# A change to a kernel

A Trainium2 kernel in Tile for eight cores. Each change is traced through the code before it is run; then its result is given, and at the end why.

## The inputs

From the reference program:

~~~python
D_MODEL = 1024
BATCH = 1
SEQ = 512
DEPTH = 2
N_MIXERS = 2
N_SSD_LAYERS = (DEPTH + 1) // 2
N_DSA_LAYERS = DEPTH // 2
EPS = 1e-6
SSD_EXPAND = 2
SSD_D_INNER = SSD_EXPAND * D_MODEL
SSD_HEAD_DIM = 64
SSD_HEADS = SSD_D_INNER // SSD_HEAD_DIM
SSD_GROUPS = 8
SSD_HEADS_PER_GROUP = SSD_HEADS // SSD_GROUPS
SSD_STATE = 128
SSD_CONV = 4
SSD_CHUNK = 128
SSD_GN = SSD_GROUPS * SSD_STATE
SSD_CONV_DIM = SSD_D_INNER + 2 * SSD_GN
SSD_PROJ = SSD_D_INNER + SSD_CONV_DIM + SSD_HEADS
ATT_HEADS = 16
ATT_KV_HEADS = 4
ATT_Q_PER_KV = ATT_HEADS // ATT_KV_HEADS
ATT_HEAD_DIM = 64
IDX_HEADS = 8
IDX_HEAD_DIM = 64
TOPK_MAX = 256
Q_BLOCK = 128
DSA_Q_END = ATT_HEADS * ATT_HEAD_DIM
DSA_K_END = DSA_Q_END + ATT_KV_HEADS * ATT_HEAD_DIM
DSA_V_END = DSA_K_END + ATT_KV_HEADS * ATT_HEAD_DIM
DSA_QI_END = DSA_V_END + IDX_HEADS * IDX_HEAD_DIM
DSA_KI_END = DSA_QI_END + IDX_HEAD_DIM
DSA_PROJ = DSA_KI_END + IDX_HEADS
MOE_GROUPS = 4
MOE_EXPERTS_PER_GROUP = 4
MOE_TOPK = 2
~~~

The reference program's inputs, by name, type and shape, before any split over the cores:

~~~text
x: bfloat16 [1, 512, 1024]
c: bfloat16 [1, 1024]
ada_w: bfloat16 [2, 1024, 6144]
ada_b: bfloat16 [2, 6144]
norm_mix: bfloat16 [2, 1024]
norm_ffn: bfloat16 [2, 1024]
ssd_w_in: bfloat16 [1, 1024, 6176]
ssd_conv_w: bfloat16 [1, 4, 4096]
ssd_conv_b: bfloat16 [1, 4096]
ssd_dt_bias: bfloat16 [1, 32]
ssd_a_log: bfloat16 [1, 32]
ssd_d: bfloat16 [1, 32]
ssd_norm: bfloat16 [1, 2048]
ssd_w_out: bfloat16 [1, 2048, 1024]
dsa_w_in: bfloat16 [1, 1024, 2120]
dsa_q_norm: bfloat16 [1, 64]
dsa_k_norm: bfloat16 [1, 64]
dsa_w_out: bfloat16 [1, 1024, 1024]
moe_w_group: bfloat16 [2, 1024, 4]
moe_b_group: bfloat16 [2, 4]
moe_w_expert: bfloat16 [2, 1024, 16]
moe_b_expert: bfloat16 [2, 16]
moe_w1: bfloat16 [2, 16, 1024, 256]
moe_w3: bfloat16 [2, 16, 1024, 256]
moe_w2: bfloat16 [2, 16, 256, 1024]
~~~

## The kernel

This version passes the check below.

~~~python
import concourse.bass as bass
from concourse import mybir
from concourse.masks import make_identity
F32 = mybir.dt.float32
BF = mybir.dt.bfloat16
F16 = mybir.dt.float16
I32 = mybir.dt.int32
AF = mybir.ActivationFunctionType
ALU = mybir.AluOpType
AX = mybir.AxisListType
G8 = [list(range(8))]
EPS = 1e-6
NEG = -1e30
def input_shard_spec():
    e8 = ("core_a", "core_b", "hbm")
    return {
        "ada_w": (None, None, e8),
        "ada_b": (None, e8),
        "moe_w1": (None, e8, None, None),
        "moe_w3": (None, e8, None, None),
        "moe_w2": (None, e8, None, None),
    }
def kernel(tc, ins, outs):
    nc = tc.nc
    V, S, PE, GP, SY = nc.vector, nc.scalar, nc.tensor, nc.gpsimd, nc.sync
    out = outs[0]
    pid = nc.partition_id()
    def mm(o, l, r, start, stop):
        PE.matmul(o, l, r, start=start, stop=stop)
    def gather(dst, src, pat, sink=None):
        with tc.collective(replica_groups=G8, shared_outs=[d for d in dst], sems=1) as cc:
            tot = 0
            for d, s, p in zip(dst, src, pat):
                kind, p = p
                tot += cc.remote_dma_broadcast_einops(d, s, remote_sem=cc.sems[0], sizes={"a": 16} if "(c a)" in p else None, **{kind: p})
            cc.wait_inc(cc.sems[0], tot, acquire=[d for d in dst])
    from contextlib import ExitStack
    with ExitStack() as es:
        cst = es.enter_context(tc.sbuf_pool(name="cst", bufs=1))
        ps = es.enter_context(tc.psum_pool(name="ps", bufs=8))
        def bank(shape, dt=F32):
            return ps.tile(shape, dt, name="bank", tag="bank")
        identf = cst.tile([128, 128], F32, name="identf")
        make_identity(nc, identf[:])
        identb = cst.tile([128, 128], BF, name="identb")
        V.tensor_copy(identb[:], identf[:])
        ones = cst.tile([128, 128], F32, name="ones")
        V.memset(ones[:], 1.0)
        blk = cst.tile([128, 128], F32, name="blk")
        V.memset(blk[:], 0.0)
        V.memset(blk[0:64, 0:64], 1.0)
        V.memset(blk[64:128, 64:128], 1.0)
        mhalf = cst.tile([128, 1], F32, name="mhalf")
        V.memset(mhalf[:], -0.5)
        one2 = cst.tile([1, 2], BF, name="one2")
        V.memset(one2[:], 0.0)
        V.memset(one2[:, 0:1], 1.0)
        oner = cst.tile([1, 64], BF, name="oner")
        V.memset(oner[:], 1.0)
        sel = cst.tile([4, 512], F32, name="sel")
        GP.memset(sel[:], 1.0)
        GP.affine_select(out=sel[:], in_=sel[:], pattern=[[1, 512]], compare_op=ALU.is_ge, fill=0.0, base=0, channel_multiplier=-128)
        GP.affine_select(out=sel[:], in_=sel[:], pattern=[[-1, 512]], compare_op=ALU.is_ge, fill=0.0, base=127, channel_multiplier=128)
        e64 = cst.tile([4, 256], F32, name="e64")
        GP.memset(e64[:], 1.0)
        GP.affine_select(out=e64[:], in_=e64[:], pattern=[[1, 256]], compare_op=ALU.is_ge, fill=0.0, base=0, channel_multiplier=-64)
        GP.affine_select(out=e64[:], in_=e64[:], pattern=[[-1, 256]], compare_op=ALU.is_ge, fill=0.0, base=63, channel_multiplier=64)
        tri = cst.tile([128, 128], F32, name="tri")
        GP.memset(tri[:], 1.0)
        GP.affine_select(out=tri[:], in_=tri[:], pattern=[[1, 128]], compare_op=ALU.is_ge, fill=0.0, base=0, channel_multiplier=-1)
        dsel = cst.tile([128, 128], F32, name="dsel")
        V.tensor_add(dsel[:, 0:64], identf[:, 0:64], identf[:, 64:128])
        V.tensor_copy(dsel[:, 64:128], dsel[:, 0:64])
        maskb = cst.tile([128, 512], F32, name="maskb")
        x0T = cst.tile([128, 8, 64], F32, name="x0T")
        x1T = cst.tile([128, 8, 64], F32, name="x1T")
        modA = [cst.tile([128, 8, 6], F32, name=f"modA{i}") for i in range(2)]
        vT = cst.tile([128, 40], F32, name="vT")
        aM = [cst.tile([128, 8], F32, name=f"aM{i}") for i in range(4)]
        wr = [cst.tile([128, 8, 20], BF, name=f"wr{i}") for i in range(2)]
        br = [cst.tile([1, 20], BF, name=f"br{i}") for i in range(2)]
        qn = cst.tile([128, 2], F32, name="qn")
        wp = es.enter_context(tc.sbuf_pool(name="wp", bufs=1))
        w1 = wp.tile([128, 2, 8, 256], BF, name="w1")
        w3 = wp.tile([128, 2, 8, 256], BF, name="w3")
        w2 = wp.tile([128, 2, 2, 1024], BF, name="w2")
        def load_moe(i):
            for e in range(2):
                SY.dma_start(out=w1[:, e], in_=ins["moe_w1"][i, e].rearrange("(k p) f -> p k f", p=128))
                SY.dma_start(out=w3[:, e], in_=ins["moe_w3"][i, e].rearrange("(k p) f -> p k f", p=128))
            for e in range(2):
                SY.dma_start(out=w2[:, e], in_=ins["moe_w2"][i, e].rearrange("(f p) d -> p f d", p=128))
        def mod(i, j):
            return modA[i][:].rearrange("p r j -> p (r j)")[:, 8 * j:8 * j + 8]
        def norm_stats(pool, x, n, scale, ones_ap):
            pass
        pAg = tc.sbuf_pool(name="pA", bufs=1)
        pA = pAg.__enter__()
        t = lambda shape, dt, name, **k: pA.tile(shape, dt, name=name, **k)
        vrow = t([40, 128], BF, "vrow")
        SY.dma_start(out=vrow[0:8, :], in_=ins["c"][0].rearrange("(k p) -> k p", p=128))
        for i in range(2):
            SY.dma_start(out=vrow[8 + 8 * i:16 + 8 * i, :], in_=ins["norm_mix"][i].rearrange("(k p) -> k p", p=128))
            SY.dma_start(out=vrow[24 + 8 * i:32 + 8 * i, :], in_=ins["norm_ffn"][i].rearrange("(k p) -> k p", p=128))
        adaw = [t([128, 8, 768], BF, f"adaw{i}", tag="adaw") for i in range(2)]
        adab = [t([1, 768], BF, f"adab{i}") for i in range(2)]
        for i in range(2):
            SY.dma_start(out=adab[i][:], in_=ins["ada_b"][i:i + 1, :])
        def load_ada(i):
            for h in range(2):
                SY.dma_start(out=adaw[i][:, 4 * h:4 * h + 4], in_=ins["ada_w"][i].rearrange("(k p) n -> p k n", p=128)[:, 4 * h:4 * h + 4])
        load_ada(0)
        x_sb = t([128, 4, 1024], BF, "x_sb", tag="xsb")
        SY.dma_start(out=x_sb[:], in_=ins["x"][0].rearrange("(c p) d -> p c d", p=128))
        xo = t([64, 1024], BF, "xo")
        for c in range(4):
            SY.dma_start(out=xo[16 * c:16 * c + 16, :], in_=ins["x"][0, bass.ds(pid * 16 + 128 * c, 16), :])
        wi = t([128, 8, 772], BF, "wi")
        win = ins["ssd_w_in"][0].rearrange("(k p) n -> p k n", p=128)
        SY.dma_start(out=wi[:, :, 768:772], in_=win[:, :, bass.ds(pid * 4 + 6144, 4)])
        SY.dma_start(out=wi[:, :, 512:640], in_=win[:, :, bass.ds(pid * 128 + 4096, 128)])
        SY.dma_start(out=wi[:, :, 640:768], in_=win[:, :, bass.ds(pid * 128 + 5120, 128)])
        SY.dma_start(out=wi[:, :, 256:512], in_=win[:, :, bass.ds(pid * 256 + 2048, 256)])
        SY.dma_start(out=wi[:, :, 0:256], in_=win[:, :, bass.ds(pid * 256, 256)])
        crow = t([22, 128], BF, "crow")
        for tt, (base, w) in enumerate([(0, 256), (128, 256), (2048, 128), (3072, 128)]):
            SY.dma_start(out=crow[4 * tt:4 * tt + 4, :], in_=ins["ssd_conv_w"][0, :, bass.ds(pid * w + base, 128)])
            SY.dma_start(out=crow[16 + tt:17 + tt, :], in_=ins["ssd_conv_b"][0:1, bass.ds(pid * w + base, 128)])
        SY.dma_start(out=crow[20:22, :], in_=ins["ssd_norm"][0, bass.ds(pid * 256, 256)].rearrange("(t c) -> t c", c=128))
        h4 = t([4, 3], BF, "h4")
        for q, nm in enumerate(["ssd_dt_bias", "ssd_a_log", "ssd_d"]):
            SY.dma_start(out=h4[:, q:q + 1], in_=ins[nm][0, bass.ds(pid * 4, 4)].rearrange("(t c) -> t c", c=1))
        for i in range(2):
            SY.dma_start(out=wr[i][:, :, 0:4], in_=ins["moe_w_group"][i].rearrange("(k p) n -> p k n", p=128))
            SY.dma_start(out=wr[i][:, :, 4:20], in_=ins["moe_w_expert"][i].rearrange("(k p) n -> p k n", p=128))
            SY.dma_start(out=br[i][:, 0:4], in_=ins["moe_b_group"][i:i + 1, :])
            SY.dma_start(out=br[i][:, 4:20], in_=ins["moe_b_expert"][i:i + 1, :])
        qnb = t([128, 2], BF, "qnb")
        for b in range(2):
            SY.dma_start(out=qnb[64 * b:64 * b + 64, 0:1], in_=ins["dsa_q_norm"][0].rearrange("(t c) -> t c", c=1))
            SY.dma_start(out=qnb[64 * b:64 * b + 64, 1:2], in_=ins["dsa_k_norm"][0].rearrange("(t c) -> t c", c=1))
        wout = t([128, 16, 1024], BF, "wout")
        for q in range(4):
            SY.dma_start(out=wout[:, 4 * q:4 * q + 4], in_=ins["ssd_w_out"][0].rearrange("(k p) n -> p k n", p=128)[:, 4 * q:4 * q + 4])
        load_moe(0)
        load_ada(1)
        tp = bank([128, 512], BF)
        PE.transpose(tp[:, 0:40], vrow[:], identb[0:40, 0:40])
        V.tensor_copy(vT[:], tp[:, 0:40])
        tp = bank([128, 512], BF)
        PE.transpose(tp[:, 0:22], crow[:], identb[0:22, 0:22])
        cT = t([128, 22], F32, "cT")
        V.tensor_copy(cT[:], tp[:, 0:22])
        V.tensor_copy(qn[:], qnb[:])
        h4f = t([4, 3], F32, "h4f")
        V.tensor_copy(h4f[:], h4[:])
        dk = bank([128, 2])
        for q in range(2):
            mm(dk[:, q:q + 1], e64[:, 128 * q:128 * q + 128], h4f[:, 2:3], True, True)
        dskip = t([128, 2], F32, "dskip")
        V.tensor_copy(dskip[:], dk[:])
        cond = t([128, 8], F32, "cond")
        S.activation(cond[:], vT[:, 0:8], AF.Silu)
        chl = t([128, 8, 2], BF, "chl")
        V.tensor_copy(chl[:, :, 0], cond[:])
        V.tensor_sub(chl[:, :, 1], cond[:], chl[:, :, 0])
        def ada(i):
            p = bank([128, 6, 2])
            for j in range(6):
                for k in range(8):
                    mm(p[:, j, :], adaw[i][:, k, 128 * j:128 * j + 128], chl[:, k, :], k == 0, False)
                mm(p[:, j, :], adab[i][:, 128 * j:128 * j + 128], one2[:], False, True)
            m = cst.tile([128, 6], F32, name=f"mloc{i}")
            V.tensor_reduce(m[:], p[:], axis=AX.X, op=ALU.add)
            gather([modA[i][:]], [m[:]], [("repeat", "R p f -> S p R f")])
            V.scalar_tensor_tensor(aM[2 * i][:], mod(i, 1), 1.0, vT[:, 8 + 8 * i:16 + 8 * i], ALU.add, ALU.mult)
            V.scalar_tensor_tensor(aM[2 * i + 1][:], mod(i, 4), 1.0, vT[:, 24 + 8 * i:32 + 8 * i], ALU.add, ALU.mult)
        ada(0)
        ss = t([128, 4], F32, "ss")
        junk = t([128, 1024], BF, "junk")
        for c in range(4):
            S.activation(junk[:], x_sb[:, c, :], AF.Square, accum_out=ss[:, c:c + 1])
        V.tensor_scalar(ss[:], ss[:], 1.0 / 1024, EPS, ALU.mult, ALU.add)
        rs = t([128, 4], F32, "rs")
        GP.tensor_tensor(rs[:], ss[:], mhalf[:].to_broadcast([128, 4]), ALU.pow)
        rbp = bank([128, 512])
        for c in range(4):
            dg = t([128, 128], F32, "dg", bufs=2)
            V.tensor_scalar(dg[:], identf[:], rs[:, c:c + 1], None, ALU.mult)
            mm(rbp[:, 128 * c:128 * c + 128], ones[:], dg[:], True, True)
        rb = t([128, 512], F32, "rb")
        V.tensor_copy(rb[:], rbp[:])
        hh = t([128, 8, 2, 512], BF, "hh")
        xr = [t([128, 4, 512], F32, f"xr{q}", tag=f"xr{q}") for q in range(2)]
        for k in range(8):
            tp = bank([128, 512], BF)
            for c in range(4):
                PE.transpose(tp[:, 128 * c:128 * c + 128], x_sb[:, c, 128 * k:128 * k + 128], identb[:])
            V.tensor_mul(xr[k // 4][:, k % 4, :], tp[:], rb[:])
        tp = bank([128, 512], BF)
        for k in range(8):
            PE.transpose(tp[:, 64 * k:64 * k + 64], xo[:, 128 * k:128 * k + 128], identb[0:64, 0:64])
        V.tensor_copy(x0T[:].rearrange("p k t -> p (k t)"), tp[:])
        for k in range(8):
            h32 = t([128, 512], F32, "h32", bufs=2)
            V.tensor_scalar(h32[:], xr[k // 4][:, k % 4, :], aM[0][:, k:k + 1], mod(0, 0)[:, k:k + 1], ALU.mult, ALU.add)
            S.copy(hh[:, k, 0, :], h32[:])
            GP.tensor_sub(hh[:, k, 1, :], h32[:], hh[:, k, 0, :])
        def proj(c0, w):
            p = bank([128, 512])
            for k in range(8):
                for q in range(2):
                    mm(p[0:w, :], wi[:, k, c0:c0 + w], hh[:, k, q, :], k == 0 and q == 0, k == 7 and q == 1)
            return p
        pdt = proj(768, 4)
        dtT = t([4, 512], F32, "dtT")
        S.activation(dtT[:], pdt[0:4, :], AF.Softplus, bias=h4f[:, 0:1])
        nA = t([4, 1], F32, "nA")
        S.activation(nA[:], h4f[:, 1:2], AF.Exp)
        dA = t([4, 512], F32, "dA")
        V.tensor_scalar(dA[:], dtT[:], nA[:, 0:1], -1.0, ALU.mult, ALU.mult)
        Acs = t([4, 512], F32, "Acs")
        for c in range(4):
            V.tensor_tensor_scan(Acs[:, 128 * c:128 * c + 128], ones[0:4, :], dA[:, 128 * c:128 * c + 128], 0.0, ALU.mult, ALU.add)
        tcp = bank([128, 2, 4, 4])
        for c in range(4):
            PE.transpose(tcp[:, 0, c, :], dtT[:, 128 * c:128 * c + 128], identf[0:4, 0:4])
            PE.transpose(tcp[:, 1, c, :], Acs[:, 128 * c:128 * c + 128], identf[0:4, 0:4])
        cols = t([128, 2, 4, 4], F32, "cols")
        V.tensor_copy(cols[:], tcp[:])
        Abc = t([128, 4, 512], F32, "Abc", tag="xsb")
        expA = t([128, 4, 512], F32, "expA", tag="xr0")
        for j in range(4):
            p = bank([128, 512])
            mm(p[:], sel[:, 128 * j:128 * j + 128], Acs[:], True, True)
            V.tensor_copy(Abc[:, j, :], p[:])
            S.activation(expA[:, j, :], p[:], AF.Exp)
        decE = t([128, 4, 4], F32, "decE")
        V.tensor_sub(decE[:], Abc[:].rearrange("p j (c l) -> p c j l", l=128)[:, :, :, 127], cols[:, 1])
        S.activation(decE[:], decE[:], AF.Exp)
        Dm = t([128, 4, 4, 128], F32, "Dm", tag="xr1")
        for c in range(4):
            for j in range(4):
                V.tensor_scalar(Dm[:, c, j, :], Abc[:, j, 128 * c:128 * c + 128], cols[:, 1, c, j:j + 1], 0.0, ALU.subtract, ALU.min)
            S.activation(Dm[:, c], Dm[:, c], AF.Exp)
        def conv(tt, c0, dst):
            p = proj(c0, 128)
            u = t([128, 515], F32, "u", bufs=2)
            V.memset(u[:, 0:3], 0.0)
            S.copy(u[:, 3:515], p[:])
            acc = t([128, 512], F32, "acc", bufs=2)
            V.tensor_scalar(acc[:], u[:, 0:512], cT[:, 4 * tt:4 * tt + 1], cT[:, 16 + tt:17 + tt], ALU.mult, ALU.add)
            for j in range(1, 4):
                V.scalar_tensor_tensor(acc[:], u[:, j:j + 512], cT[:, 4 * tt + j:4 * tt + j + 1], acc[:], ALU.mult, ALU.add)
            S.activation(dst, acc[:], AF.Silu)
        BT = t([128, 512], F32, "BT")
        CT = t([128, 512], F32, "CT")
        xs = t([128, 2, 512], F32, "xs")
        conv(2, 512, BT[:])
        conv(3, 640, CT[:])
        conv(0, 256, xs[:, 0, :])
        conv(1, 384, xs[:, 1, :])
        sz = t([128, 2, 512], F32, "sz")
        for q in range(2):
            p = proj(128 * q, 128)
            S.activation(sz[:, q, :], p[:], AF.Silu)
        chd = t([128, 3, 4], F32, "chd")
        V.tensor_copy(chd[:], expA[:].rearrange("p j (c l) -> p c j l", l=128)[:, 0:3, :, 127])
        V.tensor_mul(expA[:], expA[:], CT[:].unsqueeze(1).to_broadcast([128, 4, 512]))
        bp = bank([128, 4, 128])
        for c in range(4):
            PE.transpose(bp[:, c, :], BT[:, 128 * c:128 * c + 128], identf[:])
        Bt = t([128, 4, 128], F32, "Bt")
        S.copy(Bt[:], bp[:])
        Xd = t([128, 4, 4, 64], F32, "Xd", tag="Xd")
        Xe = t([128, 4, 4, 64], F32, "Xe", tag="Xe")
        for c in range(4):
            xp = bank([128, 256])
            for q in range(2):
                PE.transpose(xp[:, 128 * q:128 * q + 128], xs[:, q, 128 * c:128 * c + 128], identf[:])
            V.tensor_mul(Xd[:, c], xp[:].rearrange("p (j d) -> p j d", j=4), cols[:, 0, c, :].unsqueeze(2).to_broadcast([128, 4, 64]))
            if c < 3:
                GP.tensor_mul(Xe[:, c], Xd[:, c], decE[:, c, :].unsqueeze(2).to_broadcast([128, 4, 64]))
        for c in range(4):
            cb = bank([128, 128])
            mm(cb[:], BT[:, 128 * c:128 * c + 128], CT[:, 128 * c:128 * c + 128], True, True)
            cbm = t([128, 128], F32, "cbm", bufs=2)
            V.tensor_mul(cbm[:], cb[:], tri[:])
            V.tensor_mul(Dm[:, c], Dm[:, c], cbm[:].unsqueeze(1).to_broadcast([128, 4, 128]))
        prev = t([128, 4, 4, 64], F32, "prev")
        for c in range(3):
            sp = bank([128, 256])
            mm(sp[:], Bt[:, c, :], Xe[:, c].rearrange("p j d -> p (j d)"), True, True)
            spv = sp[:].rearrange("p (j d) -> p j d", j=4)
            if c == 0:
                V.tensor_copy(prev[:, 1], spv)
            else:
                V.tensor_mul(prev[:, c + 1], prev[:, c], chd[:, c, :].unsqueeze(2).to_broadcast([128, 4, 64]))
                V.tensor_add(prev[:, c + 1], prev[:, c + 1], spv)
        yp = [bank([128, 512]) for _ in range(2)]
        for q in range(2):
            for jj in range(2):
                j = 2 * q + jj
                for c in range(4):
                    o = yp[q][64 * jj:64 * jj + 64, 128 * c:128 * c + 128]
                    mm(o, Xd[:, c, j, :], Dm[:, c, j, :], True, c == 0)
                    if c > 0:
                        mm(o, prev[:, c, j, :], expA[:, j, 128 * c:128 * c + 128], False, True)
        y2 = t([128, 2, 512], F32, "y2", tag="Xd")
        ysq = t([128, 2, 512], F32, "ysq", tag="Xe")
        ssp = bank([128, 512])
        for q in range(2):
            V.scalar_tensor_tensor(y2[:, q, :], xs[:, q, :], dskip[:, q:q + 1], yp[q][:], ALU.mult, ALU.add)
            V.tensor_mul(y2[:, q, :], y2[:, q, :], sz[:, q, :])
            S.activation(ysq[:, q, :], y2[:, q, :], AF.Square)
            mm(ssp[:], ones[:], ysq[:, q, :], q == 0, q == 1)
        yv = t([128, 512], F32, "yv")
        V.tensor_scalar(yv[:], ssp[:], 1.0 / 256, EPS, ALU.mult, ALU.add)
        GP.tensor_tensor(yv[:], yv[:], mhalf[:].to_broadcast([128, 512]), ALU.pow)
        ysend = t([128, 8, 2, 2, 64], BF, "ysend")
        for q in range(2):
            V.scalar_tensor_tensor(y2[:, q, :], y2[:, q, :], cT[:, 20 + q:21 + q], yv[:], ALU.mult, ALU.mult)
            yq = y2[:, q, :].rearrange("p (c s a) -> p s c a", c=4, s=8)
            hi = ysend[:, :, q, 0, :].rearrange("p s (c a) -> p s c a", c=4)
            lo = ysend[:, :, q, 1, :].rearrange("p s (c a) -> p s c a", c=4)
            S.copy(hi, yq)
            V.tensor_sub(lo, yq, hi)
        yrecv = t([128, 8, 2, 2, 64], BF, "yrecv")
        gather([yrecv[:].rearrange("p r t h i -> p r (t h i)")], [ysend[:].rearrange("p s t h i -> p s (t h i)")], [("rearrange", "R p S f -> S p R f")])
        ada(1)
        po = bank([128, 8, 64])
        for d in range(8):
            for k in range(16):
                for q in range(2):
                    mm(po[:, d, :], wout[:, k, 128 * d:128 * d + 128], yrecv[:, k // 2, k % 2, q, :], k == 0 and q == 0, k == 15 and q == 1)
        for d in range(8):
            V.scalar_tensor_tensor(x1T[:, d, :], po[:, d, :], mod(0, 2)[:, d:d + 1], x0T[:, d, :], ALU.mult, ALU.add)
        pAg.__exit__(None, None, None)
        pB = es.enter_context(tc.sbuf_pool(name="pB", bufs=1))
        t2 = lambda shape, dt, name, **k: pB.tile(shape, dt, name=name, **k)
        wd = t2([128, 8, 2120], BF, "wd")
        for q in range(4):
            SY.dma_start(out=wd[:, 2 * q:2 * q + 2], in_=ins["dsa_w_in"][0].rearrange("(k p) n -> p k n", p=128)[:, 2 * q:2 * q + 2])
        wo = t2([128, 8, 1024], BF, "wo")
        for b in range(2):
            SY.dma_start(out=wo[:, 4 * b:4 * b + 4], in_=ins["dsa_w_out"][0].rearrange("(k p) n -> p k n", p=128)[:, 4 * b:4 * b + 4])
        io = t2([128, 624], I32, "io")
        GP.iota(io[:], pattern=[[1, 624]], base=-112, channel_multiplier=0)
        iof = t2([128, 624], F32, "iof")
        V.tensor_copy(iof[:], io[:])
        pc = t2([128, 1], I32, "pc")
        GP.iota(pc[:], pattern=[[0, 1]], base=0, channel_multiplier=1)
        pf = t2([128, 4], F32, "pf")
        V.tensor_copy(pf[:, 0:1], pc[:])
        V.tensor_scalar(pf[:, 1:2], pf[:, 0:1], 64.0, -64.0, ALU.is_ge, ALU.mult)
        V.tensor_add(pf[:, 0:1], pf[:, 0:1], pf[:, 1:2])
        V.tensor_copy(pf[:, 2:3], pf[:, 0:1])
        for m in range(1, 4):
            V.tensor_scalar(pf[:, 1:2], pf[:, 0:1], 16.0 * m, 112.0, ALU.is_ge, ALU.mult)
            V.tensor_add(pf[:, 2:3], pf[:, 2:3], pf[:, 1:2])
        V.tensor_scalar(iof[:], iof[:], pf[:, 2:3], NEG, ALU.is_gt, ALU.mult)
        V.tensor_copy(maskb[:], iof[:, bass.ds(112 - pid * 16, 512)])
        def make_h(x, a, sh, hl):
            sq = t2([128, 8, 64], F32, "hsq")
            S.activation(sq[:], x[:], AF.Square)
            p = bank([128, 64])
            for k in range(8):
                mm(p[:], ones[:], sq[:, k, :], k == 0, k == 7)
            r = t2([128, 64], F32, "hr")
            V.tensor_scalar(r[:], p[:], 1.0 / 1024, EPS, ALU.mult, ALU.add)
            GP.tensor_tensor(r[:], r[:], mhalf[:].to_broadcast([128, 64]), ALU.pow)
            V.tensor_mul(sq[:], x[:], r[:].unsqueeze(1).to_broadcast([128, 8, 64]))
            V.tensor_mul(sq[:], sq[:], a.unsqueeze(2).to_broadcast([128, 8, 64]))
            V.tensor_add(sq[:], sq[:], sh.unsqueeze(2).to_broadcast([128, 8, 64]))
            V.tensor_copy(hl[:, :, 0, :], sq[:])
            V.tensor_sub(hl[:, :, 1, :], sq[:], hl[:, :, 0, :])
        def moe(i, x, xn, nq):
            hl = t2([128, 8, 2, 64], BF, "hl")
            make_h(x, aM[2 * i + 1][:], mod(i, 3), hl)
            hall = t2([128, 8, 8, nq, 64], BF, "hall")
            if nq == 2:
                gather([hall[:].rearrange("p r k h i -> p r (k h i)")], [hl[:].rearrange("p k h i -> p (k h i)")], [("repeat", "R p f -> S p R f")])
            else:
                h1 = t2([128, 8, 64], BF, "h1")
                V.tensor_copy(h1[:], hl[:, :, 0, :])
                gather([hall[:].rearrange("p r k h i -> p r (k h i)")], [h1[:].rearrange("p k i -> p (k i)")], [("repeat", "R p f -> S p R f")])
            rp = bank([64, 20])
            for k in range(8):
                for q in range(2):
                    mm(rp[:], hl[:, k, q, :], wr[i][:, k, :], k == 0 and q == 0, False)
            mm(rp[:], oner[:], br[i][:], False, True)
            lg = t2([64, 20], F32, "lg")
            V.tensor_copy(lg[:], rp[:])
            sm = t2([64, 40], F32, "sm")
            gm, ng, gs, w21, mxs = sm[:, 0:1], sm[:, 1:2], sm[:, 2:3], sm[:, 3:4], sm[:, 8:16]
            V.tensor_reduce(gm, lg[:, 0:4], axis=AX.X, op=ALU.max)
            V.tensor_scalar(ng, gm, -1.0, None, ALU.mult)
            S.activation(sm[:, 16:20], lg[:, 0:4], AF.Exp, bias=ng, accum_out=gs)
            oh = sm[:, 20:24]
            V.tensor_scalar(oh, lg[:, 0:4], gm, None, ALU.is_ge)
            V.tensor_scalar(oh, oh, -1.0, -NEG, ALU.add, ALU.mult)
            el = t2([64, 4, 4], F32, "el")
            V.tensor_add(el[:], lg[:, 4:20].rearrange("p (g e) -> p g e", g=4), oh.unsqueeze(2).to_broadcast([64, 4, 4]))
            V.max(mxs, el[:].rearrange("p g e -> p (g e)"))
            nv = sm[:, 24:25]
            V.tensor_scalar(nv, mxs[:, 0:1], -1.0, None, ALU.mult)
            S.activation(w21, mxs[:, 1:2], AF.Exp, bias=nv)
            V.scalar_tensor_tensor(gs, w21, 1.0, gs, ALU.add, ALU.mult)
            V.reciprocal(gs, gs)
            cm = t2([64, 16], F32, "cm")
            cm2 = t2([64, 16], F32, "cm2")
            S.activation(cm2[:], el[:].rearrange("p g e -> p (g e)"), AF.Exp, bias=nv)
            V.tensor_scalar(cm[:], el[:].rearrange("p g e -> p (g e)"), mxs[:, 1:2], gs, ALU.is_ge, ALU.mult)
            V.tensor_mul(cm[:], cm[:], cm2[:])
            ctp = bank([16, 64])
            PE.transpose(ctp[:], cm[:], identf[0:64, 0:64])
            cs = t2([16, 64], F32, "cs")
            V.tensor_copy(cs[:], ctp[:])
            cr = t2([2, 8, 64], F32, "cr")
            gather([cr[:]], [cs[:]], [("rearrange", "R (S e) t -> S e R t")])
            hid = t2([128, 2, 2, nq, 512], BF, "hid")
            for e in range(2):
                cbp = bank([128, 512])
                mm(cbp[:], sel[0:2, 128 * e:128 * e + 128], cr[:].rearrange("e r t -> e (r t)"), True, True)
                cb = t2([128, 512], F32, "cb", bufs=2)
                S.copy(cb[:], cbp[:])
                for f in range(2):
                    pp = []
                    for w in (w1, w3):
                        p = bank([128, 512])
                        for k in range(8):
                            for q in range(nq):
                                mm(p[:], w[:, e, k, 128 * f:128 * f + 128], hall[:, :, k, q, :], k == 0 and q == 0, k == 7 and q == nq - 1)
                        pp.append(p)
                    s = t2([128, 512], F32, "s", bufs=2)
                    S.activation(s[:], pp[0][:], AF.Silu)
                    GP.tensor_mul(s[:], s[:], cb[:])
                    if nq == 2:
                        V.tensor_mul(s[:], s[:], pp[1][:])
                        S.copy(hid[:, e, f, 0, :], s[:])
                        GP.tensor_sub(hid[:, e, f, 1, :], s[:], hid[:, e, f, 0, :])
                    else:
                        V.tensor_mul(hid[:, e, f, 0, :], s[:], pp[1][:])
            for hf in range(2):
                osend = t2([128, 8, 4, 64], F32, "osend", bufs=1)
                for dd in range(4):
                    d = 4 * hf + dd
                    p = bank([128, 512])
                    n = 0
                    for e in range(2):
                        for f in range(2):
                            for q in range(nq):
                                mm(p[:], w2[:, e, f, 128 * d:128 * d + 128], hid[:, e, f, q, :], n == 0, n == 4 * nq - 1)
                                n += 1
                    (S.copy if d % 2 else V.tensor_copy)(osend[:, :, dd, :], p[:].rearrange("p (r t) -> p r t", r=8))
                orecv = t2([128, 8, 4, 64], F32, "orecv", bufs=1)
                gather([orecv[:].rearrange("p r d t -> p r (d t)")], [osend[:].rearrange("p s d t -> p s (d t)")], [("rearrange", "R p S f -> S p R f")])
                osum = t2([128, 4, 64], F32, "osum", bufs=2)
                V.tensor_reduce(osum[:], orecv[:].rearrange("p r d t -> p d t r"), axis=AX.X, op=ALU.add)
                for dd in range(4):
                    d = 4 * hf + dd
                    V.scalar_tensor_tensor(xn[:, d, :], osum[:, dd, :], mod(i, 5)[:, d:d + 1], x[:, d, :], ALU.mult, ALU.add)
        moe(0, x1T, x0T, 2)
        load_moe(1)
        hl = t2([128, 8, 2, 64], BF, "hl")
        make_h(x0T, aM[2][:], mod(1, 0), hl)
        def pj(o, cols_ap):
            for k in range(8):
                for q in range(2):
                    mm(o, cols_ap(k), hl[:, k, q, :], k == 0 and q == 0, k == 7 and q == 1)
        kp = bank([128, 3, 64])
        for P in range(2):
            pj(kp[:, P, :], lambda k: wd[:, k, 1024 + 128 * P:1152 + 128 * P])
        for b in range(2):
            pj(kp[64 * b:64 * b + 64, 2, :], lambda k: wd[:, k, 2048:2112])
        vp = bank([64, 256])
        for k in range(8):
            for q in range(2):
                mm(vp[:], hl[:, k, q, :], wd[:, k, 1280:1536], k == 0 and q == 0, k == 7 and q == 1)
        qsq = t2([128, 10, 64], F32, "qsq")
        rq = t2([128, 10, 64], F32, "rq")
        def qk_rstd(lo, n, src):
            S.activation(qsq[:, lo:lo + n, :], src, AF.Square)
            p = bank([128, n, 64])
            mm(p[:], blk[:], qsq[:, lo:lo + n, :], True, True)
            V.tensor_scalar(rq[:, lo:lo + n, :], p[:], 1.0 / 64, EPS, ALU.mult, ALU.add)
            GP.tensor_tensor(rq[:, lo:lo + n, :], rq[:, lo:lo + n, :], mhalf[:].unsqueeze(2).to_broadcast([128, n, 64]), ALU.pow)
        qk_rstd(8, 2, kp[:, 0:2, :])
        kpk = t2([128, 192], F32, "kpk")
        kpk16 = kpk[:, 0:128].bitcast(F16).rearrange("p (P b i) -> p P b i", P=2, b=2)
        for b in range(2):
            h = slice(64 * b, 64 * b + 64)
            V.scalar_tensor_tensor(kpk16[h, :, b, :], kp[h, 0:2, :], qn[h, 1:2], rq[h, 8:10, :], ALU.mult, ALU.mult)
        V.tensor_copy(kpk16[64:128, :, 0, :], kpk16[0:64, :, 0, :])
        V.tensor_copy(kpk16[0:64, :, 1, :], kpk16[64:128, :, 1, :])
        V.tensor_copy(kpk[:, 128:192], kp[:, 2, :])
        vs = t2([64, 256], BF, "vs")
        S.copy(vs[:], vp[:])
        kall = t2([128, 8, 192], F32, "kall")
        vall = t2([128, 4, 256], BF, "vall")
        gather([kall[:], vall[:]], [kpk[:], vs[:]], [("repeat", "R p f -> S p R f"), ("repeat", "R (c a) f -> S (R a) c f")])
        qp = bank([128, 8, 64])
        for u in range(8):
            pj(qp[:, u, :], lambda k: wd[:, k, 128 * u:128 * u + 128])
        qip = bank([128, 4, 64])
        for q4 in range(4):
            pj(qip[:, q4, :], lambda k: wd[:, k, 1536 + 128 * q4:1664 + 128 * q4])
        qi = t2([128, 4, 64], F32, "qi")
        S.copy(qi[:], qip[:])
        wip = bank([128, 4])
        for b in range(2):
            for k in range(8):
                for q in range(2):
                    mm(wip[64 * b:64 * b + 64, :], hl[:, k, q, :], wd[:, k, 2112:2120].rearrange("p (a b c) -> p b c a", a=2, b=2)[:, b], k == 0 and q == 0, k == 7 and q == 1)
        wcol = t2([128, 4], F32, "wcol")
        V.tensor_copy(wcol[:], wip[:])
        qk_rstd(0, 8, qp[:])
        qh = t2([128, 8, 64], F16, "qh")
        V.scalar_tensor_tensor(qh[:], qp[:], qn[:, 0:1], rq[:, 0:8, :], ALU.mult, ALU.mult)
        kiv = kall[:, :, 128:192].rearrange("p r (c a) -> p c r a", c=4)
        scp = bank([128, 512])
        for q4 in range(4):
            b, pr = q4 // 2, q4 % 2
            rp = bank([128, 512])
            mm(rp[:], qi[64 * b:64 * b + 64, 2 * pr:2 * pr + 2, :].rearrange("p u t -> p (u t)"), kiv[64 * b:64 * b + 64], True, True)
            rl = t2([128, 512], F32, "rl", bufs=2)
            if q4 % 2:
                V.tensor_scalar(rl[:], rp[:], 0.0, None, ALU.max)
            else:
                S.activation(rl[:], rp[:], AF.Relu)
            wt = t2([128, 128], F32, "wt", bufs=2)
            V.tensor_scalar(wt[:], dsel[:], wcol[:, q4:q4 + 1], None, ALU.mult)
            mm(scp[:], wt[:], rl[:], q4 == 0, q4 == 3)
        scf = t2([128, 512], F32, "scf")
        V.tensor_add(scf[:], scp[:], maskb[:])
        tk = t2([128, 256], F32, "tk")
        V.tensor_copy(tk[0:64, :], scf[0:64, 0:256])
        V.tensor_copy(tk[64:128, :], scf[64:128, 256:512])
        L = t2([128, 128], F32, "L")
        for r in range(16):
            V.max(L[:, 8 * r:8 * r + 8], tk[:])
            if r < 15:
                V.match_replace(tk[:], L[:, 8 * r:8 * r + 8], tk[:], -3e38)
        Lx = t2([128, 128], F32, "Lx")
        V.tensor_copy(Lx[0:64, :], L[64:128, :])
        V.tensor_copy(Lx[64:128, :], L[0:64, :])
        mn = t2([128, 128], F32, "mn")
        V.tensor_tensor(mn[:, 0:127], L[:, 0:127], Lx[:, 0:127][:, ::-1], ALU.min)
        V.tensor_tensor(mn[:, 127:128], L[:, 127:128], Lx[:, 127:128], ALU.max)
        thr = t2([128, 1], F32, "thr")
        V.tensor_reduce(thr[:], mn[:], axis=AX.X, op=ALU.max)
        mb = t2([128, 512], F32, "mb")
        V.tensor_scalar(mb[:], scf[:], thr[:, 0:1], NEG, ALU.is_lt, ALU.mult)
        GP.tensor_add(mb[:], mb[:], maskb[:])
        oT = t2([128, 8, 64], BF, "oT")
        k16 = kall[:].rearrange("p r f -> p (r f)").bitcast(F16).rearrange("p (r f) -> p r f", r=8)
        for kv in range(4):
            kv16 = k16[:, :, 64 * kv:64 * kv + 64].rearrange("p r (c a) -> p c r a", c=4)
            op = bank([128, 128])
            for b in range(2):
                sp = bank([128, 512])
                mm(sp[:], qh[64 * b:64 * b + 64, 2 * kv:2 * kv + 2, :].rearrange("p u t -> p (u t)"), kv16[64 * b:64 * b + 64], True, True)
                sm = t2([128, 512], F32, "smx", bufs=2)
                V.tensor_add(sm[:], sp[:], mb[:])
                st = t2([128, 4], F32, "st", bufs=2)
                V.tensor_reduce(st[:, 0:1], sm[:], axis=AX.X, op=ALU.max)
                V.tensor_scalar(st[:, 1:2], st[:, 0:1], -0.125, None, ALU.mult)
                pb = t2([128, 512], BF, "pb", bufs=2)
                S.activation(pb[:], sm[:], AF.Exp, bias=st[:, 1:2], scale=0.125, accum_out=st[:, 2:3])
                V.reciprocal(st[:, 3:4], st[:, 2:3])
                V.tensor_scalar(pb[:], pb[:], st[:, 3:4], None, ALU.mult)
                tp = bank([128, 4, 128], BF)
                for c in range(4):
                    PE.transpose(tp[:, c, :], pb[:, 128 * c:128 * c + 128], identb[:])
                pt = t2([128, 4, 128], BF, "pt", bufs=2)
                S.copy(pt[:], tp[:])
                for c in range(4):
                    mm(op[64 * b:64 * b + 64, :], vall[:, c, 64 * kv:64 * kv + 64], pt[:, c, :], c == 0, c == 3)
            V.tensor_copy(oT[:, 2 * kv:2 * kv + 2, :], op[:].rearrange("p (g t) -> p g t", g=2))
        po = bank([128, 8, 64])
        for d in range(8):
            for k in range(8):
                mm(po[:, d, :], wo[:, k, 128 * d:128 * d + 128], oT[:, k, :], k == 0, k == 7)
        for d in range(8):
            V.scalar_tensor_tensor(x1T[:, d, :], po[:, d, :], mod(1, 2)[:, d:d + 1], x0T[:, d, :], ALU.mult, ALU.add)
        moe(1, x1T, x0T, 1)
        ob = t2([64, 8, 128], BF, "ob")
        for hf in range(2):
            tp = bank([64, 4, 128])
            for k in range(4):
                PE.transpose(tp[:, k, :], x0T[:, 4 * hf + k, :], identf[:])
            V.tensor_copy(ob[:, 4 * hf:4 * hf + 4, :], tp[:])
        oall = t2([64, 8, 1024], BF, "oall")
        gather([oall[:]], [ob[:].rearrange("p k d -> p (k d)")], [("repeat", "R p f -> S p R f")])
        ov = out[0].rearrange("(c R a) d -> c a R d", c=4, R=8)
        for c in range(4):
            SY.dma_start(out=ov[c], in_=oall[16 * c:16 * c + 16])
~~~

## The check

Each version is built for the chip and then run in the instruction-level simulator with its race detector on. The run must end, and the outputs must be finite and agree with the reference within bounds. A version can fail by a data race, a semaphore race, a deadlock, NaN or inf, wrong values, a read of memory that it has not written, or a refusal by the build. The simulator fills memory that was never written with NaN and refuses most reads of bytes that still belong to an earlier tile. Tile gives a tile its slot at its first write; tiles of one tag take their slots in the order in which the code first writes them, while other ready work may be reordered; a deadlock over slots is found when the kernel is built.

## Change 1, to the kernel above

~~~diff
--- before.py
+++ after.py
@@ -50,8 +50,6 @@
         V.memset(blk[:], 0.0)
         V.memset(blk[0:64, 0:64], 1.0)
         V.memset(blk[64:128, 64:128], 1.0)
-        mhalf = cst.tile([128, 1], F32, name="mhalf")
-        V.memset(mhalf[:], -0.5)
         one2 = cst.tile([1, 2], BF, name="one2")
         V.memset(one2[:], 0.0)
         V.memset(one2[:, 0:1], 1.0)
@@ -92,8 +90,12 @@
                 SY.dma_start(out=w2[:, e], in_=ins["moe_w2"][i, e].rearrange("(f p) d -> p f d", p=128))
         def mod(i, j):
             return modA[i][:].rearrange("p r j -> p (r j)")[:, 8 * j:8 * j + 8]
-        def norm_stats(pool, x, n, scale, ones_ap):
-            pass
+        def rsqrt(y, v, tmp):
+            V.tensor_scalar(y.bitcast(I32), v.bitcast(I32), -0.5, 1597463007.0, ALU.mult, ALU.add)
+            for _ in range(3):
+                V.tensor_mul(tmp, y, y)
+                V.scalar_tensor_tensor(tmp, tmp, -0.5, v, ALU.mult, ALU.mult)
+                V.scalar_tensor_tensor(y, tmp, 1.5, y, ALU.add, ALU.mult)
         pAg = tc.sbuf_pool(name="pA", bufs=1)
         pA = pAg.__enter__()
         t = lambda shape, dt, name, **k: pA.tile(shape, dt, name=name, **k)
@@ -182,12 +184,16 @@
             S.activation(junk[:], x_sb[:, c, :], AF.Square, accum_out=ss[:, c:c + 1])
         V.tensor_scalar(ss[:], ss[:], 1.0 / 1024, EPS, ALU.mult, ALU.add)
         rs = t([128, 4], F32, "rs")
-        GP.tensor_tensor(rs[:], ss[:], mhalf[:].to_broadcast([128, 4]), ALU.pow)
-        rbp = bank([128, 512])
-        for c in range(4):
-            dg = t([128, 128], F32, "dg", bufs=2)
-            V.tensor_scalar(dg[:], identf[:], rs[:, c:c + 1], None, ALU.mult)
-            mm(rbp[:, 128 * c:128 * c + 128], ones[:], dg[:], True, True)
+        rtmp = t([128, 4], F32, "rtmp")
+        def bcast_rstd(ss, rs):
+            rsqrt(rs[:], ss[:], rtmp[:])
+            rbp = bank([128, 512])
+            for c in range(4):
+                dg = t([128, 128], F32, "dg", bufs=2)
+                V.tensor_scalar(dg[:], identf[:], rs[:, c:c + 1], None, ALU.mult)
+                mm(rbp[:, 128 * c:128 * c + 128], ones[:], dg[:], True, True)
+            return rbp
+        rbp = bcast_rstd(ss, rs)
         rb = t([128, 512], F32, "rb")
         V.tensor_copy(rb[:], rbp[:])
         hh = t([128, 8, 2, 512], BF, "hh")
@@ -308,15 +314,16 @@
                         mm(o, prev[:, c, j, :], expA[:, j, 128 * c:128 * c + 128], False, True)
         y2 = t([128, 2, 512], F32, "y2", tag="Xd")
         ysq = t([128, 2, 512], F32, "ysq", tag="Xe")
-        ssp = bank([128, 512])
+        ssp = bank([128, 4])
         for q in range(2):
             V.scalar_tensor_tensor(y2[:, q, :], xs[:, q, :], dskip[:, q:q + 1], yp[q][:], ALU.mult, ALU.add)
             V.tensor_mul(y2[:, q, :], y2[:, q, :], sz[:, q, :])
             S.activation(ysq[:, q, :], y2[:, q, :], AF.Square)
-            mm(ssp[:], ones[:], ysq[:, q, :], q == 0, q == 1)
-        yv = t([128, 512], F32, "yv")
-        V.tensor_scalar(yv[:], ssp[:], 1.0 / 256, EPS, ALU.mult, ALU.add)
-        GP.tensor_tensor(yv[:], yv[:], mhalf[:].to_broadcast([128, 512]), ALU.pow)
+        for c in range(4):
+            for q in range(2):
+                mm(ssp[:, c:c + 1], ysq[:, q, 128 * c:128 * c + 128], ones[:, 0:1], q == 0, q == 1)
+        V.tensor_scalar(ss[:], ssp[:], 1.0 / 256, EPS, ALU.mult, ALU.add)
+        yv = bcast_rstd(ss, rs)
         ysend = t([128, 8, 2, 2, 64], BF, "ysend")
         for q in range(2):
             V.scalar_tensor_tensor(y2[:, q, :], y2[:, q, :], cT[:, 20 + q:21 + q], yv[:], ALU.mult, ALU.mult)
@@ -366,9 +373,11 @@
             p = bank([128, 64])
             for k in range(8):
                 mm(p[:], ones[:], sq[:, k, :], k == 0, k == 7)
+            v = t2([128, 64], F32, "hv")
             r = t2([128, 64], F32, "hr")
-            V.tensor_scalar(r[:], p[:], 1.0 / 1024, EPS, ALU.mult, ALU.add)
-            GP.tensor_tensor(r[:], r[:], mhalf[:].to_broadcast([128, 64]), ALU.pow)
+            tm = t2([128, 64], F32, "htm")
+            V.tensor_scalar(v[:], p[:], 1.0 / 1024, EPS, ALU.mult, ALU.add)
+            rsqrt(r[:], v[:], tm[:])
             V.tensor_mul(sq[:], x[:], r[:].unsqueeze(1).to_broadcast([128, 8, 64]))
             V.tensor_mul(sq[:], sq[:], a.unsqueeze(2).to_broadcast([128, 8, 64]))
             V.tensor_add(sq[:], sq[:], sh.unsqueeze(2).to_broadcast([128, 8, 64]))
@@ -478,19 +487,19 @@
             for q in range(2):
                 mm(vp[:], hl[:, k, q, :], wd[:, k, 1280:1536], k == 0 and q == 0, k == 7 and q == 1)
         qsq = t2([128, 10, 64], F32, "qsq")
-        rq = t2([128, 10, 64], F32, "rq")
-        def qk_rstd(lo, n, src):
-            S.activation(qsq[:, lo:lo + n, :], src, AF.Square)
-            p = bank([128, n, 64])
-            mm(p[:], blk[:], qsq[:, lo:lo + n, :], True, True)
-            V.tensor_scalar(rq[:, lo:lo + n, :], p[:], 1.0 / 64, EPS, ALU.mult, ALU.add)
-            GP.tensor_tensor(rq[:, lo:lo + n, :], rq[:, lo:lo + n, :], mhalf[:].unsqueeze(2).to_broadcast([128, n, 64]), ALU.pow)
-        qk_rstd(8, 2, kp[:, 0:2, :])
+        kv_ = t2([128, 2, 64], F32, "kv_")
+        kr = t2([128, 2, 64], F32, "kr")
+        ktm = t2([128, 2, 64], F32, "ktm")
+        S.activation(qsq[:, 8:10, :], kp[:, 0:2, :], AF.Square)
+        kss = bank([128, 2, 64])
+        mm(kss[:], blk[:], qsq[:, 8:10, :], True, True)
+        V.tensor_scalar(kv_[:], kss[:], 1.0 / 64, EPS, ALU.mult, ALU.add)
+        rsqrt(kr[:], kv_[:], ktm[:])
         kpk = t2([128, 192], F32, "kpk")
         kpk16 = kpk[:, 0:128].bitcast(F16).rearrange("p (P b i) -> p P b i", P=2, b=2)
         for b in range(2):
             h = slice(64 * b, 64 * b + 64)
-            V.scalar_tensor_tensor(kpk16[h, :, b, :], kp[h, 0:2, :], qn[h, 1:2], rq[h, 8:10, :], ALU.mult, ALU.mult)
+            V.scalar_tensor_tensor(kpk16[h, :, b, :], kp[h, 0:2, :], qn[h, 1:2], kr[h], ALU.mult, ALU.mult)
         V.tensor_copy(kpk16[64:128, :, 0, :], kpk16[0:64, :, 0, :])
         V.tensor_copy(kpk16[0:64, :, 1, :], kpk16[64:128, :, 1, :])
         V.tensor_copy(kpk[:, 128:192], kp[:, 2, :])
@@ -514,9 +523,16 @@
                     mm(wip[64 * b:64 * b + 64, :], hl[:, k, q, :], wd[:, k, 2112:2120].rearrange("p (a b c) -> p b c a", a=2, b=2)[:, b], k == 0 and q == 0, k == 7 and q == 1)
         wcol = t2([128, 4], F32, "wcol")
         V.tensor_copy(wcol[:], wip[:])
-        qk_rstd(0, 8, qp[:])
+        S.activation(qsq[:, 0:8, :], qp[:], AF.Square)
         qh = t2([128, 8, 64], F16, "qh")
-        V.scalar_tensor_tensor(qh[:], qp[:], qn[:, 0:1], rq[:, 0:8, :], ALU.mult, ALU.mult)
+        V.tensor_scalar(qh[:], qp[:], qn[:, 0:1], None, ALU.mult)
+        qss = bank([128, 8])
+        for kv in range(4):
+            for b in range(2):
+                mm(qss[:, 2 * kv + b:2 * kv + b + 1], qsq[64 * b:64 * b + 64, 2 * kv:2 * kv + 2, :].rearrange("p u t -> p (u t)"), ones[64 * b:64 * b + 64, 0:1], True, True)
+        rq = t2([128, 3, 8], F32, "rq")
+        V.tensor_scalar(rq[:, 1], qss[:], 1.0 / 64, EPS, ALU.mult, ALU.add)
+        rsqrt(rq[:, 0], rq[:, 1], rq[:, 2])
         kiv = kall[:, :, 128:192].rearrange("p r (c a) -> p c r a", c=4)
         scp = bank([128, 512])
         for q4 in range(4):
@@ -561,7 +577,7 @@
                 sp = bank([128, 512])
                 mm(sp[:], qh[64 * b:64 * b + 64, 2 * kv:2 * kv + 2, :].rearrange("p u t -> p (u t)"), kv16[64 * b:64 * b + 64], True, True)
                 sm = t2([128, 512], F32, "smx", bufs=2)
-                V.tensor_add(sm[:], sp[:], mb[:])
+                V.scalar_tensor_tensor(sm[:], sp[:], rq[:, 0, 2 * kv + b:2 * kv + b + 1], mb[:], ALU.mult, ALU.add)
                 st = t2([128, 4], F32, "st", bufs=2)
                 V.tensor_reduce(st[:, 0:1], sm[:], axis=AX.X, op=ALU.max)
                 V.tensor_scalar(st[:, 1:2], st[:, 0:1], -0.125, None, ALU.mult)
~~~

### Trace

1. The hunks, in order.
   - Constants: `mhalf` goes.
   - `norm_stats` becomes `rsqrt(y, v, tmp)`, VectorE only, with an int32 view for the seed.
   - First norm: new `rtmp` [128,4]; `bcast_rstd` holds the `dg`/`rbp` loop.
   - SSD norm: `ssp` shrinks to [128,4], filled by eight N=1 matmuls; `yv` becomes a PSUM bank.
   - `make_h`: new `hv`, `htm`; the pow becomes `rsqrt`.
   - Key norm: `qk_rstd` is replaced by `kv_`, `kr`, `ktm` and bank `kss`.
   - Query norm: `qh` is left unnormalised; new bank `qss` [128,8]; `rq` becomes [128,3,8].
   - Attention: the score add becomes `scalar_tensor_tensor` with the column `rq[:, 0, 2 * kv + b]`.

2. Is any name left dangling? The old readers of `mhalf` are the first norm, the SSD norm, `make_h` and `qk_rstd`, and all four are rewritten. `norm_stats` had no caller. `rsqrt` is defined before its first call. No removed name is still read.

3. Is the seed sound? `V.tensor_scalar(y.bitcast(I32), v.bitcast(I32), -0.5, 1597463007.0, ALU.mult, ALU.add)` converts the int32 bits to fp32. The Trainium skill's VectorE page says that integers are exact only below 2^24. For v = 1.0 the bits are 1065353216; half, negated, is -532676608, and the sum is about 1064786400, which fits int32. Rounding loses tens of units out of a mantissa of 2^23, negligible in a guess that is a few per cent off.

   Each trip forms y², then -0.5·y²·v, then (that + 1.5)·y. The error goes from about 3e-2 to near 2e-3, 5e-6 and then fp32 rounding. Since v is at least EPS, no zero enters. The seed writes all of `y` before it is read, and `tmp` is written by the multiply before its first read. The views keep four-byte elements, so shapes agree. This closes on the arithmetic.

4. First norm: `rs` is written by `rsqrt` before `dg` reads it, and the four matmuls give rbp[m, 128c+j] = rs[j,c], as before. `dg` has two slots; its third tile waits for the first matmul to read the first tile, and that matmul needs nothing later. This closes.

5. SSD norm: `mm(ssp[:, c:c + 1], ysq[:, q, 128 * c:128 * c + 128], ones[:, 0:1], q == 0, q == 1)`. K is 128, M is 128 tokens and N is 1. For c=0, q=0 starts column 0 and q=1 adds to it; for c=1, q=0 clears the bank's bits after column 0 is complete. Column 2 follows the same way, and the last pair ends column 3. Could a clear break an open group? No: `q` is the inner loop, so only one group is open at a time. The sum covers 256 channels, matching `1.0 / 256`.

   `ss` and `rs` are rewritten after their old readers, which Tile tracks. `yv` is now PSUM: `V.scalar_tensor_tensor(y2[:, q, :], y2[:, q, :], cT[...], yv[:], ...)` has one PSUM tensor input, within the one allowed. The bank is released after q=1, and nothing before that waits for a later bank.

6. `make_h`: `v` is written from `p`, `r` by the seed, `tm` by the product. All three are [128,64] and `r` is read as before. The tags have one slot, and the last uses in one call precede the next call's writes on VectorE. Space: pB gains 512 + 1536 + 96 bytes and loses 2560; pA loses 2048 and gains a few. There is no pressure.

7. Key norm: `kss` [128,2,64] is summed through `blk`, so each half receives its own 64 rows. `kr[h]` is [64,2,64], matching `kp[h, 0:2, :]`. The tensor inputs are one PSUM and one SBUF, and the pointer scalar `qn[h, 1:2]` starts on the same partition. This closes.

8. Query arithmetic: `qh` is q times the norm weight. `sp` has row 64u+t, and its scale must be the rstd of head (b, 2kv+u), token t. The matmul into `qss[:, 2 * kv + b:2 * kv + b + 1]` takes `qsq[64 * b:64 * b + 64, 2 * kv:2 * kv + 2, :]` flattened as (u t), so row 64u+t holds the right sum. For kv=0,b=0 it is column 0; kv=1,b=1 is column 3; kv=3,b=1 is column 7. All eight columns are written before `rq[:, 1]` reads them. The scale multiplies before `mb` is added, so the mask is not scaled. Values are right if the matmuls land intact.

9. Do they land intact? `ones[64 * b:64 * b + 64, 0:1]` and the `qsq` slice start at partition 0 for b=0 and 64 for b=1. K is 64, so the row tile is rows 0–63 for b=0 and rows 64–127 for b=1. Each output spans partitions 0–127 of the single tile `qss`, hence one bank and all four quadrants.

   The order is column 0 from row tile 0, column 1 from row tile 64, column 2 from row tile 0, up to column 7 from row tile 64. All are independent, with `True, True`, and nothing between them waits. The Trainium skill's PSUM page says that different row tiles cannot access one bank at the same time, that software must synchronise them, and that two such writes into one bank × quadrant collide, giving silently wrong sums at one or two columns.

   Does Tile order them? Two TensorE instructions in one bank get queue order only, and that is not enough across row tiles; the Tile page's advice is to give each row tile its own PSUM tile. Start order does not keep the two halves of the array from running together, as the TensorE page describes for row tiling. Disjoint columns do not help, since the conflict is by bank.

10. Is there the same pattern elsewhere? The indexer's `rp = bank([128, 512])` is taken inside the `q4` loop and `sp = bank([128, 512])` inside the `b` loop, so their row tiles use separate banks. `op[64 * b:64 * b + 64, :]` has K=128 and differs only by column tile. `wip` and `kp` likewise contract 128 rows. The K=1 bias matmuls overlap rows 0 onward with the K=128 matmuls before them, so they are not disjoint row tiles. `qss` is the only bank here fed from two disjoint row tiles.

11. The attention read: `V.scalar_tensor_tensor(sm[:], sp[:], rq[:, 0, 2 * kv + b:2 * kv + b + 1], mb[:], ALU.mult, ALU.add)` has one PSUM input, one SBUF tensor and a written scalar. It is legal.

12. Weighing: arithmetic, space, slot order and operands close. One fault stands: the eight `qss` matmuls alternate between row tiles 0 and 64 in one bank with no ordering beyond the queue. The forecast is a PSUM bank conflict there, reported as a race. The remaining doubt is whether the check flags two TensorE writes; if it does not, the values agree and the version passes.

Verdict before the run: it fails with a data race (chance of passing: 36 in 100).

### Result

The version failed with a data race.

~~~text
concourse.bass_interp.WorkerRaceCondition: Worker process crashed during simulation: 1 (exit code 1), 2 (exit code 1), 3 (exit code 1), 4 (exit code 1), 5 (exit code 1), 6 (exit code 1), 7 (exit code 1), 8 (exit code 1)
Worker 1 raised bass_rust.PsumBankConflict: PSUM bank conflict (core 0): PE WRITE(bank_1913) and the earlier PE WRITE(bank_1913) both use PSUM bank 5, partitions 0-31, and nothing orders them: the earlier instruction is PE instruction #2160 and engine PE is only synchronized with PE instructions through #1967. PSUM collision: two Tensor Engine matmuls from different row tiles (stationary operands at SBUF partitions 0 and 64, tiling mode 64x128) write the same PSUM bank quadrant (partitions 0-127 and 0-127) without ordering. The PE array runs different row tiles of one tiling mode concurrently; [cut]
Prior Instruction I-1914 :  PE Matmult wait:S[Activation_88]>=61 out=[dt.float32@bank_1913_set:[[8, 128], [1, 1]]] in=[dt.float32@ones_114_set:[[128, 64], [1, 1]], dt.float32@qsq_1646_set:[[640, 64], [1, 128]]] start_tensor_calc=True stop_tensor_calc=True tile_size=(64, 128) tile_position=(0, 0)  layer=timed_kernel
Current Instruction I-1915 :  PE Matmult out=[dt.float32@bank_1913_set+1:[[8, 128], [1, 1]]] in=[dt.float32@ones_114_set+8192:[[128, 64], [1, 1]], dt.float32@qsq_1646_set+40960:[[640, 64], [1, 128]]] start_tensor_calc=True stop_tensor_calc=True tile_size=(64, 128) tile_position=(64, 0)  layer=timed_kernel
Prior Instruction Traceback:
File "kernel.py", line 532, in kernel
mm(qss[:, 2 * kv + b:2 * kv + b + 1], qsq[64 * b:64 * b + 64, 2 * kv:2 * kv + 2, :].rearrange("p u t -> p (u t)"), ones[64 * b:64 * b + 64, 0:1], True, True)
File "kernel.py", line 29, in mm
PE.matmul(o, l, r, start=start, stop=stop)
~~~

## Trying a fix

Step 9 found this fault: I-1914 and I-1915 are the qss matmuls of line 532 for columns 0 and 1, from row tiles 0 and 64, both writing bank 5 of bank_1913 unordered. One bank per b keeps both row tiles; the columns become 4 * b + kv.

~~~diff
--- before.py
+++ after.py
@@ -527,10 +527,11 @@
         qh = t2([128, 8, 64], F16, "qh")
         V.tensor_scalar(qh[:], qp[:], qn[:, 0:1], None, ALU.mult)
-        qss = bank([128, 8])
+        qss = [bank([128, 4]) for _ in range(2)]
         for kv in range(4):
             for b in range(2):
-                mm(qss[:, 2 * kv + b:2 * kv + b + 1], qsq[64 * b:64 * b + 64, 2 * kv:2 * kv + 2, :].rearrange("p u t -> p (u t)"), ones[64 * b:64 * b + 64, 0:1], True, True)
+                mm(qss[b][:, kv:kv + 1], qsq[64 * b:64 * b + 64, 2 * kv:2 * kv + 2, :].rearrange("p u t -> p (u t)"), ones[64 * b:64 * b + 64, 0:1], True, True)
         rq = t2([128, 3, 8], F32, "rq")
-        V.tensor_scalar(rq[:, 1], qss[:], 1.0 / 64, EPS, ALU.mult, ALU.add)
+        for b in range(2):
+            V.tensor_scalar(rq[:, 1, 4 * b:4 * b + 4], qss[b][:], 1.0 / 64, EPS, ALU.mult, ALU.add)
         rsqrt(rq[:, 0], rq[:, 1], rq[:, 2])
         kiv = kall[:, :, 128:192].rearrange("p r (c a) -> p c r a", c=4)
@@ -578,5 +579,5 @@
                 mm(sp[:], qh[64 * b:64 * b + 64, 2 * kv:2 * kv + 2, :].rearrange("p u t -> p (u t)"), kv16[64 * b:64 * b + 64], True, True)
                 sm = t2([128, 512], F32, "smx", bufs=2)
-                V.scalar_tensor_tensor(sm[:], sp[:], rq[:, 0, 2 * kv + b:2 * kv + b + 1], mb[:], ALU.mult, ALU.add)
+                V.scalar_tensor_tensor(sm[:], sp[:], rq[:, 0, 4 * b + kv:4 * b + kv + 1], mb[:], ALU.mult, ALU.add)
                 st = t2([128, 4], F32, "st", bufs=2)
                 V.tensor_reduce(st[:, 0:1], sm[:], axis=AX.X, op=ALU.max)
~~~

Each bank now receives matmuls from one row tile only, so queue order suffices inside it. Both VectorE writes together fill all eight columns of rq[:, 1], and the attention line reads the matching column. One more bank is taken from the eight, and its reader waits for no later bank, so no slot deadlock follows. The remaining risk is a value error in the seed or the float16 qh that the race hid. Chance of passing: 88 in 100.

The patched version passed the check.

The pass bears the cause out: with each row tile's columns in a bank of its own, no conflict is reported and the values agree. This cures the fault; it adds no wait between the two row tiles and leaves them free to overlap. It gives up a second bank of the eight and a second small `V.tensor_scalar`; the rest of the change stays. The patched version was not run on a chip.

## Why change 1 failed

The deciding rule is in the Trainium skill's PSUM page: software must synchronise different row tiles that write one bank, and disjoint columns do not help. Before the change `qk_rstd` contracted all 128 rows through `blk`, so its bank had one row tile.

A chip is exposed to the same fault: that page measured error 1004 at four or more fp32 columns per matmul and silently wrong sums at one or two; here each matmul writes one column.

The trace in hindsight. The forecast was right, and step 9 decided it: it names the bank, the two row tiles and the missing order. Step 10 holds too: the K=1 bias matmuls, with `one2` and with `oner`, share row 0 with the K=128 matmuls before them, and `qss` is the only bank fed from two disjoint row tiles. The first run settles step 12's doubt whether two TensorE writes are flagged. The pass of the patched version agrees with steps 3 and 8, which found the arithmetic sound.

To carry over. When a change writes one quadrant of a PSUM bank from matmuls whose operands start at different SBUF partitions with K below 128, check whether they are different row tiles of one tiling mode; if so, and nothing orders their writes, give each its own bank, contract all rows in one matmul, or make the later one wait until the earlier has completed.
